# A change to a kernel

A Trainium2 kernel in raw Bass. Each change is traced through the code before it is run; then its result is given, and at the end why.

## The inputs

From the reference program:

~~~python
D_MODEL = 1024
BATCH = 1
SEQ = 256
DEPTH = 2
CHUNK = 64
NORM_EPS = 1e-6
ROPE_BASE = 10000.0
RET_HEADS = 4
RET_DK = 128
RET_DV = 128
RET_QK_W = RET_HEADS * RET_DK
RET_W = RET_HEADS * RET_DV
RET_GN_EPS = 1e-5
RWKV_HEAD = 64
RWKV_HEADS = 8
RWKV_W = RWKV_HEADS * RWKV_HEAD
RWKV_DECAY_LORA = 64
RWKV_AAA_LORA = 64
RWKV_GATE_LORA = 160
RWKV_GN_EPS = 64e-5
RWKV_SPLITS = (RWKV_W, 2 * RWKV_W, 3 * RWKV_W, 3 * RWKV_W + RWKV_DECAY_LORA, 3 * RWKV_W + RWKV_DECAY_LORA + RWKV_AAA_LORA)
RWKV_COLS = 3 * RWKV_W + RWKV_DECAY_LORA + RWKV_AAA_LORA + RWKV_GATE_LORA
MLA_HEADS = 8
MLA_Q_LORA = 256
MLA_KV_LORA = 128
MLA_NOPE = 64
MLA_ROPE = 32
MLA_V = 64
MLA_W = MLA_HEADS * MLA_V
Q_BLOCK = 128
N_BRANCH = 3
BRANCH_W = 512
IN_SIZES = (RET_QK_W, RET_QK_W, RET_W, RET_W, RWKV_COLS, MLA_Q_LORA, MLA_KV_LORA + MLA_ROPE, N_BRANCH * D_MODEL)
IN_SPLITS = tuple(np.cumsum(IN_SIZES)[:-1].tolist())
IN_COLS = sum(IN_SIZES)
D_FF = 2816
N_EXPERTS = 8
TOP_K = 2
~~~

The reference program's inputs, by name, type and shape:

~~~text
x: float32 [1, 256, 1024]
positions: int32 [1, 256]
attn_norm: float32 [2, 1024]
w_in: float32 [2, 1024, 7360]
rwkv_mu: float32 [2, 1824]
rwkv_w0: float32 [2, 512]
rwkv_w2: float32 [2, 64, 512]
rwkv_a0: float32 [2, 512]
rwkv_a2: float32 [2, 64, 512]
rwkv_g2: float32 [2, 160, 512]
rwkv_k_k: float32 [2, 512]
rwkv_k_a: float32 [2, 512]
rwkv_r_k: float32 [2, 8, 64]
rwkv_lnx_w: float32 [2, 512]
mla_q_norm: float32 [2, 256]
mla_w_qb: float32 [2, 256, 768]
mla_kv_norm: float32 [2, 128]
mla_w_kvb: float32 [2, 128, 1024]
w_branch: float32 [2, 3, 512, 1024]
w_o: float32 [2, 1024, 1024]
ffn_norm: float32 [2, 1024]
ffn_w_gate: float32 [1, 1024, 2816]
ffn_w_up: float32 [1, 1024, 2816]
ffn_w_down: float32 [1, 2816, 1024]
moe_router: float32 [1, 1024, 8]
moe_w_gate: float32 [1, 8, 1024, 3584]
moe_w_up: float32 [1, 8, 1024, 3584]
moe_w_down: float32 [1, 8, 3584, 1024]
final_norm: float32 [1024]
~~~

## The kernel

This version passes the check below. Parts that the changes do not touch are left out, as marked.

~~~python
import numpy as np
import concourse.bass as bass
from concourse import mybir
F32 = mybir.dt.float32
I32 = mybir.dt.int32
ALU = mybir.AluOpType
ACT = mybir.ActivationFunctionType
AX = mybir.AxisListType
P = 128
SEQ, D, DEPTH, CHUNK = 256, 1024, 2, 64
T = SEQ // P
KD = D // P
# ... lines 13 to 18 left out
DFF, NE, FE = 2816, 8, 3584
# ... lines 20 to 22 left out
BANKS = 8
SLOT = 4096
F32R = mybir.dt.float32r
HALF = SLOT // 2
# ... lines 27 to 38 left out
CAP = (64, 96)
GROUPS = (2, 3)
GROUP = 32
SEL = CAP[0] + CAP[1]
C_RET, C_RWKV, C_MLA, C_GATE = 0, 2048, 2048 + RWCOLS, 2048 + RWCOLS + MLAC
def constants():
# ... lines 45 to 49 left out
    c["order"] = np.tile(np.array([1e6] + list(range(1, NE))), (P, 1))
    c["rank"] = np.tile(np.array([j // 2 if j % 2 else (NE // 2 - 1 + j // 2 if j else NE - 1) for j in range(NE)]), (P, 1))
    c["base"] = np.tile(np.array([SEL * (j // 2) + CAP[0] * (j % 2) - 1 for j in range(NE)]), (P, 1))
# ... lines 53 to 59 stand in the diff
    strict, incl = sc < tc, sc <= tc
    c["pair_mask"] = np.concatenate([-1.0 * strict, incl, -1.0 * strict, incl], 1)
# ... lines 62 to 89 left out
    return out, np.ascontiguousarray(np.concatenate([v.astype(np.float32) for v in c.values()], 1))
CONST_AT, CONST = constants()
# ... lines 92 to 117 left out
IN_PANELS = [(C_RWKV + 1536, LORA), (C_RWKV, 512), (C_RWKV + 512, 512), (C_RWKV + 1024, 512),
# ... lines 119 to 122 left out
    A, V = "act", "vec"
# ... lines 124 to 173 left out
JOB_AT = {n: i for i, (n, _) in enumerate(JOBS)}
def place_jobs():
    bank_of, before, last = {}, {}, {b: -1 for b in range(BANKS)}
    for k, (name, _) in enumerate(JOBS):
        base, l = name.split(".")
        first, middle, final = (JOB_AT[f"{n}.{l}"] for n in ("mT00", "gt5", "gt11"))
        own = 4 if k <= middle else 2
# ... lines 181 to 184 left out
        last[b] = k
    return bank_of, before
BANK_OF, BEFORE = place_jobs()
PANELS = panels()
PAIRS = NE // 2
FURTHER = 6
ITEMS = NE + FURTHER
# ... lines 192 to 226 stand in the diff
        return 2 * max(m for m in range(n) if table[m] == i) + 2
    earlier = TABLES[:where] if where == BETWEEN else ()
    return 2 * (max(m for m in range(2 * UNITS) if any(i == b[m] for b in (TABLES[BETWEEN], *earlier))) - 2 * UNITS) + 2
def loads_before(where, n):
    table = TABLES[where]
# ... lines 232 to 235 left out
class Own:
    def __init__(self, eng, name, step_sem, freed_sem):
        self.eng, self.name, self.step_sem, self.freed_sem = eng, name, step_sem, freed_sem
        self.count, self.last = {}, None
    def step(self, ins, sem=None):
        sem = sem or self.step_sem
        self.count[id(sem)] = self.count.get(id(sem), 0) + 1
        ins.then_inc(sem, 1)
        self.last = (sem, self.count[id(sem)])
    def free(self, ins, job):
        self.step(ins, self.freed_sem)
        assert JOBS[JOB_AT[job]][1] == self.name
        assert self.count[id(self.freed_sem)] == freed_count(JOB_AT[job], self.name), job
    def settle(self):
        self.eng.wait_ge(*self.last)
class Signals:
    def __init__(self, nc):
        new = nc.alloc_semaphore
# ... lines 254 to 331 left out
        self.route_diff = new("route_diff")
        self.mask_ready = new("mask_ready")
# ... lines 334 to 343 stand in the diff
        self.o_half_used = [new(f"o_half{j}_used") for j in range(2)]
# ... lines 345 to 347 left out
        self.half_done = new("half_done")
        self.gathered = new("gathered")
# ... lines 350 to 354 left out
        self.eht_ready = new("eht_ready")
# ... lines 356 to 361 stand in the diff
        self.scattered = new("scattered")
        self.h_added = new("h_added")
        self.half_sum_ready = new("half_sum_ready")
        self.fin_ready = new("fin_ready")
# ... lines 366 to 372 stand in the diff
        if where is None:
            where = at[0]
            at[0] += size
        return nc.alloc_sbuf_tensor_at(name, shape, dt, offset=where)
# ... lines 377 to 384 left out
    stat = sb("stat", [P, 8, 16])
    den = sb("den", [P, NH, T])
    smax_at = at[0]
    smax = sb("smax", [P, NH, T])
    pos_i = sb("pos_i", [P, T], I32, where=smax_at)
# ... lines 390 to 396 stand in the diff
    h = sb("h", [P, T, D])
    hnT_at = at[0]
    hnT = sb("hnT", [P, KD, SEQ])
    hn_at = at[0]
    hn = sb("hn", [P, T, D])
# ... lines 402 to 405 left out
    E = at[0] + -(at[0] + VEC_COLS * 4) % even
# ... lines 407 to 422 left out
    B = at[0]
# ... lines 424 to 481 left out
    slot_at = [E + 16512, ec_at, ring_half[0][0], B + 24576, pr_at + 16384, E, ring_half[1][0], B + 40960,
               ring_half[2][0], hnT_at]
    slots = [sb(f"slot{i}", [P, 2 * HALF], where=w) for i, w in enumerate(slot_at)]
    assert len(slots) == SLOTS and pr_at + 32768 <= ec_at and hn_at == hnT_at + 8192
    xg_at = cst_at + 1536
# ... lines 487 to 496 stand in the diff
    ehm = sb("ehm", [P, 2, 768], where=ehT_at + 10752)
    squares = sb("squares", [P, D], where=ehT_at)
# ... lines 499 to 501 left out
    def tab(name, shape, dt=F32):
        where = small[0]
        small[0] += -(-int(np.prod(shape[1:])) * 4 // 32) * 32
        return sb(name, shape, dt, where=where)
    rt = tab("rt", [P, 16, T, NE])
    sel4 = tab("sel4", [P, T, 2 * P])
    spos = tab("spos", [P, T, ITEMS])
    comb = tab("comb", [P, T, ITEMS])
    onehot = tab("onehot", [P, NE, NE])
    pick = tab("pick", [P, T, NE, NE])
    pick2 = tab("pick2", [P, T, FURTHER, NE])
    dist = tab("dist", [P, FURTHER, NE])
    owns = tab("owns", [P, FURTHER, NE])
# ... lines 515 to 521 stand in the diff
    lT = sb("lT", [P, T, P], where=B + 6656)
# ... lines 523 to 530 stand in the diff
        o, n = CONST_AT[name]
        return cst[:, o + a:o + (n if b is None else b)]
# ... lines 533 to 537 left out
    def each(ap, n=T):
        return ap.unsqueeze(1).to_broadcast([ap.shape[0], n, ap.shape[1]])
    def wide(ap, n):
        return ap.unsqueeze(len(ap.shape)).to_broadcast(list(ap.shape) + [n])
    psum = nc.alloc_psum_tensor("bank", [P, BANKS * 512], F32)
    banks = [psum[:, 512 * i:512 * i + 512] for i in range(BANKS)]
    TURN = 6 * 512
    s = Signals(nc)
    x_loaded = [nc.alloc_semaphore(f"x{t}_loaded") for t in range(T)]
    unit_loaded = [nc.alloc_semaphore(f"unit{i}_loaded") for i in range(SLOTS)]
# ... lines 548 to 551 left out
    def product(eng, job):
        eng.wait_ge(s.product_ready, JOB_AT[job] + 1)
        return banks[BANK_OF[job]]
    def read_out(eng, job):
        k = JOB_AT[job]
        eng.wait_ge(freed[JOBS[k][1]], freed_count(k, JOBS[k][1]))
    def used_up(n):
        kind, l, j, _ = PANELS[n]
# ... lines 560 to 573 left out
    def in_half_used(eng, l, q):
        if q % 2:
            eng.wait_ge(s.product_ready, JOB_AT[f"in{q // 2}_1.{l}"] + 1)
        else:
            eng.wait_ge(s.i_half_used, NIN // 2 * l + q // 2 + 1)
    def ffn_half_used(eng, q):
        if q < 24 and q % 2:
            eng.wait_ge(s.product_ready, JOB_AT[f"f{'gu'[q // 2 % 2]}{q // 4}1.0"] + 1)
        else:
            eng.wait_ge(s.f_half_used, q // 2 + 1 if q < 24 else q - 24 + 13)
    def g_quarter(l, n, ring=ring):
        return ring[:, PANELS.index(("gate", l, n // 4, 1)) % RING, QUARTER * (n % 4):QUARTER * (n % 4) + QUARTER]
    def g_quarter_used(eng, l, n):
        if n % 4 == 3:
            eng.wait_ge(s.product_ready, JOB_AT[f"gt{n // 4 * 2 + 1}.{l}"] + 1)
        else:
            eng.wait_ge(s.g_used, QUARTERS // 4 * 3 * l + n // 4 * 3 + n % 4 + 1)
    def g_panel_loaded(eng, l, n):
        if n % 4 == 0:
            m = PANELS.index(("gate", l, n // 4, 1))
            eng.wait_ge(slot_loaded[m % RING], panel_loaded(m))
# ... lines 595 to 601 left out
    def done_halves(eng, pair, j, n):
        eng.wait_ge(s.half_done, pair * (2 * HALVES) + (HALVES * j + n))
# ... lines 604 to 607 left out
    def glu_cols(j, k, r):
        n = 256 if r < 3 else P
        at_, width = glu_bank(j, r), GROUPS[k] * n
        both = psum[:, at_:at_ + 2 * width].rearrange("p (g u n) -> p g u n", u=2, n=n)
        return both[:, :, 0, :], both[:, :, 1, :], width
    def glus(eng, pair, n):
        eng.wait_ge(s.glu_ready, pair * 8 + (n + 1))
    def down_parts(j, k, last=False):
        if j and last:
# ... lines 617 to 624 stand in the diff
        return w.rearrange("(p c) n -> p c n", p=P)
# ... lines 626 to 630 left out
    def _(sp):
        sp.dma_start(cst[:, 0:P], const[:, 0:P]).then_inc(s.ident_loaded, 16)
        sp.dma_start(h[:, 0, :], x[0, 0:P, :]).then_inc(x_loaded[0], 16)
        def unit(e, j, u, where, part=slice(0, 2 * HALF), sem=None):
            i = slot_of(where, UNITS * j + u)
            src = moe_units[e, u:u + 1].rearrange("o q (p n) -> p (o q n)", p=P)
            sp.dma_start(slots[i][:, part], src[:, part]).then_inc(sem or unit_loaded[i], 16)
        low, high = slice(0, HALF), slice(HALF, 2 * HALF)
        def first_unit(u, part=slice(0, 2 * HALF)):
            unit(slice(0, 1), 0, u, FIRST, part, s.low_half_loaded[u] if part is low else None)
        for n, (kind, l, j, _) in enumerate(PANELS):
# ... lines 642 to 651 left out
            if n == RING:
# ... lines 653 to 660 stand in the diff
                k = w.shape[0] // P
                dst = slot[:, 0:k * width].rearrange("p (c n) -> p c n", c=k)
                sp.dma_start(dst, rows(w)[:, :, c0:c0 + width]).then_inc(sem, 16)
            if n < 2:
                c0, width = IN_PANELS[j]
                for part, loaded in ((slice(0, 4), s.early_loaded[n]), (slice(4, KD), sem)):
                    sp.dma_start(slot[:, part.start * width:part.stop * width].rearrange("p (c n) -> p c n", c=4),
                                 rows(w_in[l])[:, part, c0:c0 + width]).then_inc(loaded, 16)
# ... lines 669 to 688 left out
            elif kind == "o" and j:
                for part, loaded in ((slice(0, 4), s.o_half_loaded), (slice(4, KD), sem)):
                    sp.dma_start(slot[:, part.start * 512:part.stop * 512].rearrange("p (c n) -> p c n", c=4),
                                 rows(w_o[l])[:, part, 512:1024]).then_inc(loaded, 16)
# ... lines 693 to 716 left out
        first_unit(7, high)
# ... lines 718 to 724 stand in the diff
                first_unit(u, low)
            sp.wait_ge(s.half_done, freed_by(FIRST, u))
            first_unit(u, high if u == SLOTS else slice(0, 2 * HALF))
# ... lines 728 to 734 stand in the diff
                    unit(bass.ds(e, 1), j, u, where, slice(0, HALF))
# ... lines 736 to 757 stand in the diff
                sp.wait_ge(s.fin_ready, 2 * t + u + 1)
                sp.dma_start(out[0, t * P:(t + 1) * P, cols], fin[:, t, cols]).then_inc(s.out_stored, 16)
        sp.wait_ge(s.out_stored, 16 * 2 * T)
    @block.gpsimd
    def _(pool):
# ... lines 763 to 765 left out
        pool.dma_start(router[:], moe_router[0].rearrange("(c p) n -> p c n", p=P)).then_inc(s.router_loaded, 16)
        own = Own(pool, "pool", s.pool_step, None)
        G = nc.gpsimd
# ... lines 769 to 778 left out
        for l in range(DEPTH):
# ... lines 780 to 815 left out
            for n in range(4, 16):
# ... lines 817 to 821 left out
                G.tensor_copy(g_hi[G_PLACE[n]][:], g_quarter(l, n)).then_inc(s.pool_g_hi_ready, 1)
            for n in range(6):
                pool.wait_ge(s.k_hi_ready, 8 * l + n + 1)
                G.tensor_tensor(k_quarter(l, n, ring_lo)[0], k_quarter(l, n)[0], k_hi_of(l, n)[:].bitcast(F32),
                                ALU.subtract).then_inc(s.k_lo_ready, 1)
# ... lines 827 to 830 left out
        for p in range(4):
            part = slice(GROUP * p, GROUP * p + GROUP)
            pool.wait_ge(s.router_wide, p + 1)
            G.tensor_copy(fold[part, :], cst[part, GROUP * p:GROUP * p + NE]).then_inc(s.router_wide, 1)
        pool.wait_ge(s.router_wide, 5)
# ... lines 836 to 857 stand in the diff
        A = nc.scalar
# ... lines 859 to 864 left out
        def copy_out(job, dst, cols=None, rows_=P, scale=1.0):
# ... lines 866 to 1177 left out
        def gathered_out(k):
            act.wait_ge(s.gathered, 2 * k + 1)
            o = CAP[0] * k
            for c in range(4):
                A.activation(xg[:, c, o:o + CAP[k]], psum[:, TURN + P * c:TURN + P * c + CAP[k]], ACT.Copy,
                             scale=gains[:, 1, 1, c:c + 1]).then_inc(s.act_xg_ready, 1)
        def pair_out(pair):
            act.wait_ge(s.gathered, pair * 3 + 5)
            for c in range(3):
                A.activation(xg[:, c, :], psum[:, SEL * c:SEL * c + SEL], ACT.Copy,
                             scale=gains[:, 1, 1, c:c + 1]).then_inc(s.act_xg_ready, 1)
# ... lines 1189 to 1193 left out
        A.activation(den[:, 0, 0:1], C("ident", 0, 1), ACT.Silu).then_inc(s.ey_ready, 1)
        def turn_of_two(pair, first, last):
            for j in range(2):
                k = kind_of(j, last)
                for r in range(ROUNDS):
                    gate_, _, width = glu_cols(j, k, r)
                    done_halves(act, pair, j, round_end(r))
                    glus(act, pair, 4 * j + r)
                    A.activation(by_group(esg[:, 0:width], r), gate_, ACT.Silu).then_inc(s.silu_ready, 1)
# ... lines 1203 to 1216 stand in the diff
                    n = 256 * GROUPS[k]
                    A.activation(ey[:, 0:n], psum[:, 1536 * j:1536 * j + n], ACT.Copy).then_inc(s.ey_ready, 1)
        turn_of_two(0, True, False)
        act.wait_ge(s.pairs_ready, 1)
        last_pair = act.value_load(pairs_of[0:1, 0:1], min_val=PAIRS - 1, max_val=ITEMS // 2 - 1)
# ... lines 1222 to 1224 left out
        A.activation(den[:, 0, 0:1], C("ident", 0, 1), ACT.Sqrt)
        for t in range(T):
            for u in range(2):
                act.wait_ge(s.h_added, 2 * t + u + 1)
                part = t, slice(512 * u, 512 * u + 512)
                own.step(A.activation(hn[:, part[0], part[1]], h[:, part[0], part[1]], ACT.Square, scale=D ** -0.5,
                                      accum_out=stat[:, 7, t:t + 1] if u else factor(4, t)), s.half_sum_ready)
        for t in range(T):
            norm_root(4, t)
    @block.tensor
    def _(pe):
        M, TR = nc.tensor.matmul, nc.tensor.transpose
        ident = C("ident")
# ... lines 1238 to 1257 left out
        def transpose_rows(job, src, t, u, blocks=False):
            b = bank(job)
            for i in range(4):
                n = 4 * u + i
                cols = slice(n * P, n * P + P) if blocks else slice(n, D, KD)
# ... lines 1263 to 1269 left out
        def project(job, lhs, slot, k, width, t, c0=0, row=None, half_used=None):
# ... lines 1271 to 1284 left out
        def keep_on(dst, n):
            for _ in range(n):
                M(dst[:, 0:128], ident, ident, start=True, stop=True)
# ... lines 1288 to 1310 left out
        for l in range(DEPTH):
# ... lines 1312 to 1508 left out
            for t in range(T):
# ... lines 1510 to 1667 left out
                (last[1] or last[0]).then_inc(s.product_ready, 2)
# ... lines 1669 to 1727 left out
            if l == 0:
# ... lines 1729 to 1768 left out
                for j in range(6):
# ... lines 1770 to 1777 left out
                    for r, t in order:
                        q = 24 + 2 * j + r
                        ffn_split(q)
                        lo, _ = ffn_half(q, ring_lo)
# ... lines 1782 to 1804 left out
        b_idle = banks[7]
# ... lines 1806 to 1816 left out
        keep_on(b_idle, 2)
# ... lines 1818 to 1824 stand in the diff
        keep_on(b_idle, 2)
        def first_gather(t):
            for c in range(KD):
                ins = M(psum[:, TURN + P * c:TURN + P * c + P], h[:, t, c * P:c * P + P], sel[:, t, 0:P],
                        start=t == 0 and c % 4 == 0, stop=t == 1 and c % 4 == 3, skip_group_check=True)
                if t and c % 4 == 3:
                    ins.then_inc(s.gathered, 1)
# ... lines 1832 to 1843 left out
        def gather(k):
            width = CAP[k]
            for c in range(KD):
                to = TURN + P * c
# ... lines 1848 to 1850 left out
                if c % 4 == 3:
                    ins.then_inc(s.gathered, 1)
        def gather_pair():
            for c in range(KD):
                to = 512 * (c // 3) + SEL * (c % 3)
                for t in range(T):
                    ins = M(psum[:, to:to + SEL], h[:, t, c * P:c * P + P], sel[:, t, :], start=t == 0, stop=t == T - 1)
                if c in (2, 5, 7):
                    ins.then_inc(s.gathered, 1)
        def gathered_tokens(pair, j):
# ... lines 1861 to 1863 left out
                    pe.wait_ge(s.vec_xg_ready, j + 1)
# ... lines 1865 to 1870 stand in the diff
            pe.wait_ge(s.eht_ready, pair * 8 + (4 * j + r + 1))
            for g in range(GROUPS[k]):
                part = psum[:, TURN + width * g:TURN + width * g + width].rearrange("p (q n k) -> p n q k", q=4, k=GROUP)
                for n in range(width // P):
                    at_ = width * g + P * n
                    ins = TR(part[:, n], ehm[:, r % 2, at_:at_ + P], ident)
            ins.then_inc(s.turned, 1)
        def turn_of_two(pair, first, last):
            for j in range(2):
# ... lines 1880 to 1892 left out
                for r in range(ROUNDS):
                    base, chunks_ = glu_bank(j, r), 1 if r < 3 else 2
                    width = 512 // chunks_
                    if r == 0 and j:
# ... lines 1897 to 1902 stand in the diff
                        w = half(8 * r + m).rearrange("p (c q n) -> p c q n", c=chunks_, q=4)
# ... lines 1904 to 1907 left out
                        for c in range(chunks_):
                            x = chunks_ * m + c
                            for i in range(GROUPS[k]):
                                o = CAP[0] * k + GROUP * i
                                to = base + width * i
                                for p in range(4):
                                    ins = M(psum[GROUP * p:GROUP * p + GROUP, to:to + width], xg[:, x, o:o + GROUP],
                                            w[:, c, p, :], start=x == 0 and to % 512 == 0, stop=x == KD - 1,
                                            skip_group_check=True)
# ... lines 1917 to 1927 stand in the diff
                        if x % 8 == 0:
                            pe.wait_ge(s.eht_ready, pair * 8 + (4 * j + x // 8 + 2))
                        for parts in down_parts(j, k, last):
                            for to, i, o, c0, n in parts:
                                ins = M(psum[to:to + GROUP, o:o + n], ehT[:, x, GROUP * i:GROUP * i + GROUP],
                                        w[:, c, c0:c0 + n], start=x == 0, stop=x == 27, skip_group_check=True)
# ... lines 1934 to 1939 stand in the diff
                        pe.wait_ge(s.sel_ready, pair + 3)
# ... lines 1941 to 1951 left out
        for pair in range(STRAIGHT):
            turn_of_two(pair, pair == 0, False)
        pe.wait_ge(s.pairs_ready, 1)
        last_pair = pe.value_load(pairs_of[0:1, 0:1], min_val=PAIRS - 1, max_val=ITEMS // 2 - 1)
        with nc.Fori(STRAIGHT, last_pair, engines=bass.OrderedEngineSet([pe.engine]), hint_back_edge=True) as pair:
# ... lines 1957 to 1959 left out
        for t in range(T):
            for g in range(2):
                if t == 0:
                    pe.wait_ge((s.act_last_ready, s.vec_last_ready)[g], 1)
                for p in range(4):
                    part = slice(GROUP * p, GROUP * p + GROUP)
# ... lines 1966 to 1969 left out
    def _(dve):
        own = Own(dve, "vec", s.vec_step, s.freed_vec)
        V = nc.vector
        step, settle, free = own.step, own.settle, own.free
        def tt(out_, a, b, op):
            return V.tensor_tensor(out_, a, b, op)
# ... lines 1976 to 1989 left out
        def group_variance(y, squares, c0, width, eps, beside=None):
# ... lines 1991 to 2468 left out
        R = lambda i: rt[:, i, :, :]
# ... lines 2470 to 2485 left out
        e8 = lambda i: eight[:, i, :]
        square = lambda a: a.unsqueeze(1).to_broadcast([P, NE, NE])
        by_tile = lambda a: a.unsqueeze(1).to_broadcast([P, T] + list(a.shape[1:]))
        by_item = lambda a, n: a.unsqueeze(2).to_broadcast([P, T, n, NE])
        stt = V.scalar_tensor_tensor
        ts = V.tensor_scalar
# ... lines 2492 to 2496 left out
        def gathered_out(k):
            dve.wait_ge(s.gathered, 2 * k + 2)
            o = CAP[0] * k
            tt(xg[:, 4:KD, o:o + CAP[k]], banks[7].rearrange("p (c n) -> p c n", c=4)[:, :, 0:CAP[k]],
               wide(gains[:, 1, 1, 4:KD], CAP[k]), ALU.mult).then_inc(s.vec_xg_ready, 1)
        def pair_out(pair):
            for u, (c0, n) in enumerate(((3, 3), (6, 2))):
                dve.wait_ge(s.gathered, pair * 3 + (6 + u))
                tt(xg[:, c0:c0 + n, :], banks[1 + u][:, 0:n * SEL].rearrange("p (c n) -> p c n", c=n),
                   wide(gains[:, 1, 1, c0:c0 + n], SEL), ALU.mult).then_inc(s.vec_xg_ready, 1)
        gathered_out(0)
        b = product(dve, "count.1")
        step(stt(out=e8(1), in0=b[:, 0:NE], scalar=8.0, in1=C("order"), op0=ALU.mult, op1=ALU.subtract))
# ... lines 2510 to 2521 left out
        column = lambda a, i: a[:].rearrange("p t i -> p (t i)")[:, i]
# ... lines 2523 to 2545 left out
        step(V.tensor_copy(pairs_of[0:1, 0:2], it_f[0:1, 0:2]), s.pairs_ready)
# ... lines 2547 to 2552 stand in the diff
        step(V.reduce_sum(e8(7), pick[:, 0], AX.X))
# ... lines 2554 to 2568 left out
        own_tokens = spos[:, :, 0:NE]
# ... lines 2570 to 2582 left out
        def shares():
# ... lines 2584 to 2597 left out
            step(V.reduce_sum(comb[:, :, 0:NE], pick[:], AX.X))
            settle()
# ... lines 2600 to 2662 stand in the diff
                V.tensor_copy(weight[:, t:t + 1], column(comb, at_))
                ins = ts(sel4[:, t, :].rearrange("p (g q k) -> p g q k", g=2, q=4),
                         C("slots", 0, CAP[0]).rearrange("p (g k) -> p g k", g=2).unsqueeze(2)
                         .to_broadcast([P, 2, 4, GROUP]), column(spos, at_), None, ALU.is_equal)
            ins.then_inc(s.last_sel_ready, 1)
# ... lines 2668 to 2673 stand in the diff
                    tt(by_group(ehm[:, r % 2, 0:width], r), up, by_group(esg[:, 0:width], r), ALU.mult).then_inc(s.glu_ready, 1)
                    if r == 1 and j and last:
                        last_item(pair)
                    elif r == 1 and j:
                        for n in range(2):
                            ins = select(n, lambda t: column(spos, bass.ds(pair * 2 + (n + 2 + ITEMS * t), 1)))
# ... lines 2680 to 2685 stand in the diff
                    V.tensor_copy(ehT[:, 8 * r:8 * r + n, 0:tokens].rearrange("p c (g k) -> p g c k", k=GROUP),
                                  psum[:, TURN:TURN + n * tokens].rearrange("p (g c k) -> p g c k", c=n, k=GROUP))\
                        .then_inc(s.eht_ready, 1)
                    if first and j == 0:
                        if r == 0:
# ... lines 2691 to 2703 stand in the diff
                    gathered_out(1)
        turn_of_two(0, True, False)
        settle()
        last_pair = dve.value_load(pairs_of[0:1, 0:1], min_val=PAIRS - 1, max_val=ITEMS // 2 - 1)
        with dve.Fori(1, last_pair) as pair:
# ... lines 2709 to 2723 stand in the diff
            step(V.tensor_scalar(factor(4, t), factor(4, t), stat[:, 7, t:t + 1], EPS, ALU.add, ALU.add), s.var_ready)
        for t in range(T):
            norm_factor(4, t)
            settle()
            for u in range(2):
                cols = slice(512 * u, 512 * u + 512)
# ... lines 2730 to 2735 left out
def gain_columns(attn_norm, ffn_norm, mla_q_norm, mla_kv_norm):
    cols = []
# ... lines 2738 to 2743 left out
def expert_units(gate, up, down):
# ... lines 2745 to 2749 left out
    parts = [of(r, 1024 if r < 3 else 512) for r in range(ROUNDS)]
    parts.append(down.reshape(NE, 7, 4, P, D).transpose(0, 1, 3, 2, 4).reshape(NE, 7, 2 * P * HALF))
    return np.ascontiguousarray(np.concatenate(parts, 1))
def kernel(**inputs):
# ... lines 2754 to 2756 left out
    arrays, args = {}, []
    for name in _INS:
# ... lines 2759 to 2764 left out
        arrays[f"{name}_dram"] = a
# ... lines 2766 to 2773 stand in the diff
    return r.results[0]["out_dram"]
~~~

## The check

Each version is built for the chip and then run in the instruction-level simulator with its race detector on. The run must end, and the outputs must be finite and agree with the reference within bounds. A version can fail by a data race, a semaphore race, a deadlock, NaN or inf, wrong values, a read of memory that it has not written, or a refusal by the build. The simulator fills memory that was never written with NaN and refuses most reads of bytes that still belong to an earlier tile. The race detector takes semaphore waits and drains, with what follows from them, as order. Queue order serves between TensorE's matmuls and transposes, except in the row-tile case below; on another engine it does not order a compute instruction's write after an earlier compute instruction's read, whatever the distance. It also counts as data races, when nothing orders them, two engines on one PSUM bank and 32-partition quadrant, reads included; two matmuls from different row tiles of one tiling mode into one bank and quadrant; and two Pool instructions in which different Q7 cores both read or both write the same 16 partitions, the cores being counted from each operand's start partition. A wait on an engine's compute instruction covers its earlier compute instructions. Most reads of SBUF or PSUM bytes last written under another tensor's name are refused, padding included.

## Change 1, to the kernel above

~~~diff
--- before.py
+++ after.py
@@ -53,7 +53,7 @@
     c["caps"] = np.tile(np.array([CAP[j % 2] for j in range(NE)]), (P, 1))
     c["experts"] = np.tile(np.arange(NE, dtype=np.float64), (P, 1))
     c["earlier"] = np.tile((np.arange(NE)[None, :] < np.arange(NE)[:, None]).reshape(1, -1), (P, 1))
-    c["unit"] = np.ones((P, 4))
+    c["lane"] = np.stack([GROUP * g + i % GROUP + 1 for g in range(4)], 1)
     c["chunk_upto"] = (s <= t) & same
     c["chunk_sel"] = np.stack([i < CHUNK, i >= CHUNK], 1)
     sc, tc = s % CHUNK, np.arange(CHUNK)[None, :]
@@ -192,35 +192,25 @@
 HALVES = 42
 UNITS = 21
 SLOTS = 10
-OFTEN = [[0, 8, 17, 25, 34], [4, 12, 21, 29, 38]]
+KEPT = 9
+STEADY = list(range(KEPT)) * 3 + [0, 2, 3, 4, 5, 6, 7, 1, 8, 2, 3, 4, 5, 6, 7]
 ROUNDS = 4
 STRAIGHT = 2
-ZERO_ROW = SEL * ITEMS // 2
-EY_ROWS = ZERO_ROW + 32
-ALWAYS_STORED = SEL * (PAIRS - 1)
 def round_end(r):
     return 8 * r + 8 if r < 3 else 28
 def freed_count(k, eng):
     return sum(e == eng for _, e in JOBS[:k + 1])
 def slot_tables():
-    opening, steady = [n % SLOTS for n in range(2 * UNITS)], []
-    for n in range(2 * UNITS):
-        often = [i for i in range(2) if n in OFTEN[i]]
-        steady.append(SLOTS - 2 + often[0] if often else sum(i < SLOTS - 2 for i in steady) % (SLOTS - 2))
-    name = {i: opening[2 * UNITS - SLOTS + n] for n, i in enumerate(dict.fromkeys(steady))}
-    steady = [name[i] for i in steady]
-    oldest = sorted(range(SLOTS), key=lambda i: max(n for n in range(2 * UNITS) if steady[n] == i))
-    return opening, steady, [oldest[n % SLOTS] for n in range(2 * UNITS)]
+    opening = [n if n < SLOTS else (n - SLOTS) % KEPT for n in range(2 * UNITS)]
+    oldest = lambda table: sorted(range(KEPT), key=lambda i: max(n for n in range(2 * UNITS) if table[n] == i))
+    steady = [oldest(opening)[i] for i in STEADY]
+    return opening, steady, [oldest(steady)[n % KEPT] for n in range(2 * UNITS)]
 IN_HALVES = (0, 1, 2, 3, 6, 7, SLOTS)
 FIRST, BETWEEN, LAST = range(3)
 TABLES = slot_tables()
-LAST_USE = {i: max(n for n in range(2 * UNITS) if TABLES[LAST][n] == i) for i in range(SLOTS)}
-BACK_SLOT, GAIN_SLOT = sorted(LAST_USE, key=lambda i: LAST_USE[i])[:2]
 def slot_of(where, n):
     return TABLES[where][n]
 def freed_by(where, n):
-    if where == FIRST:
-        return 2 * (n - SLOTS + 1)
     table = TABLES[where]
     i = table[n]
     if i in table[:n]:
@@ -334,10 +324,6 @@
         self.items_ready = new("items_ready")
         self.sel_ready = new("sel_ready")
         self.early_sel_ready = new("early_sel_ready")
-        self.ey_stored = new("ey_stored")
-        self.place_ready = new("place_ready")
-        self.index_ready = new("index_ready")
-        self.back_loaded = new("back_loaded")
         self.pairs_ready = new("pairs_ready")
         self.low_half_loaded = {u: new(f"low_half{u}_loaded") for u in IN_HALVES}
         self.branch_half_used = new("branch_half_used")
@@ -356,6 +342,12 @@
         self.ey_ready = new("ey_ready")
         self.last_sel_ready = new("last_sel_ready")
         self.sel_turned = new("sel_turned")
+        self.cur_ready = new("cur_ready")
+        self.row_ready = new("row_ready")
+        self.rows_ready = new("rows_ready")
+        self.rows_scattered = new("rows_scattered")
+        self.acc_step = new("acc_step")
+        self.rows_added = new("rows_added")
         self.selT_ready = new("selT_ready")
         self.act_last_ready = new("act_last_ready")
         self.vec_last_ready = new("vec_last_ready")
@@ -366,7 +358,7 @@
         self.router_wide = new("router_wide")
 def build(nc, x, positions, all_gains, w_in, rwkv_mu, rwkv_w0, rwkv_w2, rwkv_a0, rwkv_a2, rwkv_g2, rwkv_k_k,
           rwkv_k_a, rwkv_r_k, rwkv_lnx_w, mla_w_qb, mla_w_kvb, w_branch, w_o,
-          ffn_w_gate, ffn_w_up, ffn_w_down, moe_router, moe_units, final_norm, const, zeros, out):
+          ffn_w_gate, ffn_w_up, ffn_w_down, moe_router, moe_units, final_norm, const, out):
     at = [-(-int(nc.sbuf_base) // 64) * 64]
     def sb(name, shape, dt=F32, where=None):
         size = -(-int(np.prod(shape[1:])) * 4 // 32) * 32
@@ -390,7 +382,6 @@
     pos_f = sb("pos_f", [P, T], where=smax_at + 32)
     decay_end = sb("decay_end", [P, T, 4, 2])
     router = sb("router", [P, KD, NE])
-    place_of = sb("place_of", [P, 2 * T], I32, where=smax_at)
     spare = sb("spare", [P, 1])
     even = 512
     at[0] = -(-at[0] // even) * even
@@ -487,10 +478,12 @@
     xg = sb("xg", [P, KD, SEL], where=xg_at)
     ey = sb("ey", [P, 768], where=xg_at + KD * SEL * 4)
     sel = sb("sel", [P, T, SEL], where=cosT_at)
-    selT = sb("selT", [P, 2, SEQ], where=slot_at[GAIN_SLOT])
-    fgain = sb("fgain", [P, D], where=slot_at[GAIN_SLOT] + 4096)
+    assert slot_at[SLOTS - 1] == hnT_at
+    acc = sb("acc", [P, T, D], where=hnT_at)
+    selT = sb("selT", [P, 3, SEQ], where=hn_at)
+    fgain = sb("fgain", [P, D], where=hn_at + 4096)
     gain_rows = sb("gain_rows", [KD, P], where=pr_at + 32768)
-    assert CONST_AT["unit"][0] * 4 + 16 <= 1536 and 1536 + KD * SEL * 4 <= CONST_AT["ones"][0] * 4
+    assert CONST_AT["lane"][0] * 4 + 16 <= 1536 and 1536 + KD * SEL * 4 <= CONST_AT["ones"][0] * 4
     assert 1536 + KD * SEL * 4 + 3072 <= CONST.shape[1] * 4 and pr_at + 32768 + 512 <= ec_at
     ehT_at = ec_at + 16384
     ehT = sb("ehT", [P, 28, max(CAP)], where=ehT_at)
@@ -515,7 +508,7 @@
     left = tab("left", [P, FURTHER, NE])
     eight = tab("eight", [P, 16, NE])
     it_f = tab("it_f", [P, 16])
-    place_f = tab("place_f", [P, 2, 2 * T])
+    cur = tab("cur", [P, T])
     weight = tab("weight", [P, T])
     wide_router = sb("wide_router", [P, KD, GROUP], where=B + 5120)
     fold = sb("fold", [P, NE], where=B + 6144)
@@ -523,8 +516,6 @@
     items = tab("items", [1, 16], I32)
     pairs_of = tab("pairs_of", [1, 4], I32)
     assert small[0] <= B + 24576, (small[0], B)
-    ey_rows = nc.dram_tensor("ey_rows", [EY_ROWS, D], F32, kind="Internal").ap()
-    back = [sb(f"back{j}", [P, T, D], where=slot_at[BACK_SLOT] + 8192 * j) for j in range(2)]
     fin = sb("fin", [P, T, D], where=ehT_at)
     assert B + 53248 + 4096 <= int(nc.sbuf_usable_end), (B, int(nc.sbuf_usable_end))
     def C(name, a=0, b=None):
@@ -617,8 +608,12 @@
             return [[(GROUP * p, g, 1536 + 512 * g, 256 * p, 256) for p in range(4)] for g in range(2)]
         parts = [(GROUP * (2 * g + c), g, 1536 * j, 512 * c, 512) for g in range(2) for c in range(2)]
         return [parts] + [[(GROUP * p, 2, 1536 * j + 512, 256 * p, 256) for p in range(4)]] * (GROUPS[k] > 2)
-    def ey_free(eng, pair, j, last):
-        eng.wait_ge(s.ey_stored, pair * 192 + ((128 if last else 64) * j + 16))
+    def scatter_banks(j):
+        return [1536 * (1 - j) + 512 * i for i in range(3)] + [TURN]
+    def events(j, last):
+        return 3 if j == 0 or last else 2
+    def rows_free(eng, pair, j, last):
+        eng.wait_ge(s.rows_scattered, pair * 5 + (5 + last if j else 3))
     def panel_loaded(n):
         return 16 * sum(PANELS[m][3] for m in range(n + 1) if m % RING == n % RING)
     def rows(w):
@@ -653,8 +648,6 @@
                 sp.dma_start(cst[:, P:], const[:, P:]).then_inc(s.const_loaded, 16)
             if n >= RING:
                 sp.wait_ge(*used_up(n - RING))
-            if n == PANELS.index(("gate", 0, 3, 1)):
-                sp.dma_start(ey_rows[ALWAYS_STORED:EY_ROWS, :], zeros[:, :]).then_inc(s.ey_stored, 16)
             slot = ring[:, n % RING, :]
             sem = slot_loaded[n % RING]
             def cols(w, c0, width):
@@ -718,7 +711,6 @@
         first_unit(8)
         sp.wait_ge(s.product_ready, JOB_AT["router1.1"] + 1)
         first_unit(9)
-        sp.wait_ge(s.ey_stored, 16)
         for u in range(SLOTS, UNITS):
             if u == SLOTS:
                 sp.wait_ge(s.half_done, freed_by(FIRST, u) - 1)
@@ -728,7 +720,7 @@
         sp.wait_ge(s.pairs_ready, 1)
         sp.wait_ge(s.items_ready, 1)
         sp_last = sp.value_load(pairs_of[0:1, 0:1], min_val=PAIRS - 1, max_val=ITEMS // 2 - 1)
-        def item_units(e, pair, j, where, stored, last=False):
+        def item_units(e, pair, j, where, last=False):
             for u in range(UNITS):
                 sp.wait_ge(s.half_done, pair * (2 * HALVES) + freed_by(where, UNITS * j + u))
                 if last and u == UNITS - 1:
@@ -736,22 +728,15 @@
                     unit(bass.ds(e, 1), j, u, where, slice(HALF, 2 * HALF), s.last_half_loaded)
                 else:
                     unit(bass.ds(e, 1), j, u, where)
-                if u == 7:
-                    row, k = stored
-                    sp.wait_ge(s.ey_ready, pair * 2 + (j + 1))
-                    for b, parts in enumerate(down_parts(0, k)):
-                        for to, i, _, c0, n in parts:
-                            sp.dma_start(ey_rows[bass.ds(row + GROUP * i, GROUP), c0:c0 + n],
-                                         ey[to:to + GROUP, 512 * b:512 * b + n]).then_inc(s.ey_stored, 16)
         def item_id(i):
             return sp.value_load(items[0:1, bass.ds(i, 1)], min_val=0, max_val=NE - 1)
         middle = sp.value_load(pairs_of[0:1, 1:2], min_val=PAIRS - 2, max_val=ITEMS // 2 - 2)
-        item_units(item_id(1), 0, 1, FIRST, (0, 0))
+        item_units(item_id(1), 0, 1, FIRST)
         with sp.Fori(0, middle) as n:
-            item_units(item_id(n * 2 + 2), n + 1, 0, BETWEEN, (n * SEL + CAP[0], 1))
-            item_units(item_id(n * 2 + 3), n + 1, 1, BETWEEN, (n * SEL + SEL, 0))
-        item_units(item_id(middle * 2 + 3), middle + 1, 0, LAST, (middle * SEL + CAP[0], 1))
-        item_units(item_id(sp_last * 2), sp_last, 1, LAST, (sp_last * SEL + CAP[0], 1), True)
+            item_units(item_id(n * 2 + 2), n + 1, 0, BETWEEN)
+            item_units(item_id(n * 2 + 3), n + 1, 1, BETWEEN)
+        item_units(item_id(middle * 2 + 3), middle + 1, 0, LAST)
+        item_units(item_id(sp_last * 2), sp_last, 1, LAST, True)
         for t in range(T):
             for u in range(2):
                 cols = slice(512 * u, 512 * u + 512)
@@ -836,22 +821,6 @@
         G.tensor_copy(wide_router[:, :, 0:NE], router[:]).then_inc(s.router_wide, 1)
         read_out(pool, "o11.1")
         pool.dma_start(gain_rows[:], final_norm.rearrange("(r n) -> r n", r=KD)).then_inc(s.fgain_loaded, 16)
-        pool.wait_ge(s.pairs_ready, 1)
-        last_pair = pool.value_load(pairs_of[0:1, 0:1], min_val=PAIRS - 1, max_val=ITEMS // 2 - 1)
-        pool.wait_ge(s.gathered, last_pair * 3 + 4)
-        pool.wait_ge(s.half_done, last_pair * (2 * HALVES) + (2 * LAST_USE[BACK_SLOT] + 2))
-        pool.wait_ge(s.place_ready, 1)
-        pool.wait_ge(s.ey_stored, last_pair * 192 + (128 + 16))
-        chosen = place_f[:, 0, :]
-        placed = place_f[:, 1, :]
-        G.tensor_tensor(placed, chosen, C("unit"), ALU.mult).then_inc(s.index_ready, 1)
-        pool.wait_ge(s.index_ready, 1)
-        G.tensor_copy(place_of[:], placed).then_inc(s.index_ready, 1)
-        pool.wait_ge(s.index_ready, 2)
-        for j in range(2):
-            for t in range(T):
-                pool.indirect_dma_start(back[j][:, t, :], None, ey_rows[:, :], bass.IndirectOffsetOnAxis(
-                    ap=place_of[:, T * j + t:T * j + t + 1], axis=0)).then_inc(s.back_loaded, 16)
     @block.scalar
     def _(act):
         own = Own(act, "act", s.act_step, s.freed_act)
@@ -1203,14 +1172,15 @@
                 if j and last:
                     act.wait_ge(s.sel_turned, 1)
                     A.activation(fgain[:], psum[:, 512:512 + D], ACT.Copy)
-                    A.activation(selT[:].rearrange("p g n -> p (g n)"), psum[:, 0:2 * SEQ], ACT.Copy)\
+                    A.activation(selT[:, 0:2, :].rearrange("p g n -> p (g n)"), psum[:, 0:2 * SEQ], ACT.Copy)\
                         .then_inc(s.selT_ready, 1)
                 elif j:
                     pair_out(pair)
                 elif first:
                     gathered_out(1)
                 done_halves(act, pair, j, HALVES)
-                ey_free(act, pair, j, last)
+                if j or not first:
+                    rows_free(act, pair, j, last)
                 if j and last:
                     A.activation(ey[:, 0:256], banks[3][:, 0:256], ACT.Copy).then_inc(s.act_last_ready, 1)
                 else:
@@ -1818,7 +1788,7 @@
         router_sums(1)
         m0, m1_ = rt[:, 8, 0, :], rt[:, 8, 1, :]
         b, b1 = bank("rank0.1"), bank("rank1.1")
-        keep_on(b_idle, 1)
+        M(b_idle[:, 0:128], ident, ident, start=True, stop=True).then_inc(s.rows_scattered, 3)
         pe.wait_ge(s.mask_ready, 1)
         done(M(b[:, 0:NE], C("upto"), m0, start=True, stop=True))
         M(b1[:, 0:NE], C("ones"), m0, start=True, stop=False)
@@ -1865,6 +1835,25 @@
             elif j == 0:
                 pe.wait_ge(s.act_xg_ready, pair * 3 + 8)
                 pe.wait_ge(s.vec_xg_ready, pair * 2 + 2)
+        def scatter(pair, j, i, last):
+            if i == 0:
+                pe.wait_ge(s.rows_ready, pair * 2 + j)
+                pe.wait_ge(s.ey_ready, pair * 2 + (j + 1))
+            pe.wait_ge(s.rows_added, pair * 5 + (3 * j + i))
+            for p, to in enumerate(scatter_banks(j)):
+                part = slice(GROUP * p, GROUP * p + GROUP)
+                if i < T:
+                    ins = M(psum[:, to:to + 512], selT[part, p // 2, P * i:P * i + P], ey[part, 0:512], start=True, stop=True)
+                for t in range(T if i == T else 0):
+                    ins = M(psum[:, to + 256 * t:to + 256 * t + 256], selT[part, 2, P * t:P * t + P], ey[part, 512:768],
+                            start=True, stop=True, skip_group_check=True)
+            ins.then_inc(s.rows_scattered, 1)
+        def spread_slots(pair, j):
+            pe.wait_ge(s.cur_ready, pair * 2 + (j + 1))
+            for t in range(T):
+                ins = M(psum[:, TURN + 512 + P * t:TURN + 512 + P * t + P], cur[:, t:t + 1].to_broadcast([P, P]), ident,
+                        start=True, stop=True)
+            ins.then_inc(s.row_ready, 1)
         def turn(pair, j, k, r):
             width = 256 if r < 3 else P
             glus(pe, pair, 4 * j + r + 1)
@@ -1897,6 +1886,8 @@
                         glus(pe, pair, 4)
                     elif r == 1:
                         pe.wait_ge(s.ey_ready, pair * 2 + (j + 1))
+                        if j or not first:
+                            pe.wait_ge(s.rows_added, pair * 5 + (3 * j + events(j, last)))
                     elif r > 1:
                         glus(pe, pair, 4 * j + r - 1)
                     for m in range(KD // chunks_):
@@ -1917,11 +1908,15 @@
                         ins.then_inc(s.half_done, 1)
                         if r in (1, 2) and m == 3 or r == 3 and m == 1:
                             turn(pair, j, k, r - 1)
+                        if r == 0 and m in (1, 3, 5)[:events(j, last)] and (j or not first):
+                            scatter(pair, j, m // 2, last)
                 glus(pe, pair, 4 * j + 3)
                 for m in range(14):
                     q = 28 + m
                     if m == 3:
                         turn(pair, j, k, 3)
+                        if not (j and last):
+                            spread_slots(pair, j)
                     w = half(q).rearrange("p (c n) -> p c n", c=2)
                     for c in range(2):
                         x = 2 * m + c
@@ -1934,6 +1929,7 @@
                     ins.then_inc(s.half_done, 1)
                     if m == 5 and j == 0 and first:
                         pe.wait_ge(s.eht_ready, 5)
+                        pe.wait_ge(s.rows_ready, 1)
                         pe.wait_ge(s.sel_ready, 2)
                         gather(1)
                     if m == 5 and j and not last:
@@ -2547,6 +2543,8 @@
         step(ts(it_f[:, 2:3], it_f[:, 0:1], 2.0, None, ALU.mult))
         V.tensor_copy(it_f[:, 5:6], C("ident", 0, 1)).then_inc(s.glu_ready, 1)
         V.tensor_copy(it_f[:, 6:7], C("ident", 0, 1)).then_inc(s.eht_ready, 1)
+        V.tensor_copy(it_f[:, 7:8], C("ident", 0, 1)).then_inc(s.rows_added, 3)
+        V.tensor_copy(it_f[:, 8:9], C("ident", 0, 1)).then_inc(s.acc_step, 2)
         step(tt(pick[:, 0], C("earlier").rearrange("p (e f) -> p e f", e=NE), square(e8(4)), ALU.mult))
         step(ts(e8(8), e8(4), -0.5, None, ALU.add))
         settle()
@@ -2600,63 +2598,37 @@
             step(tt(pick2[:], by_tile(owns[:]), by_item(comb[:, :, 0:NE], FURTHER), ALU.mult))
             settle()
             step(V.reduce_sum(comb[:, :, NE:ITEMS], pick2[:], AX.X))
-        def places():
-            step(tt(R(9), own_tokens, each(C("caps")), ALU.subtract))
-            step(tt(R(15), own_tokens, each(C("base")), ALU.add))
-            settle()
-            step(ts(R(10), R(9), 0.5, None, ALU.is_gt))
-            step(ts(R(11), R(9), 64.5, None, ALU.is_gt))
-            settle()
-            step(stt(out=R(11), in0=R(9), scalar=128.5, in1=R(11), op0=ALU.is_gt, op1=ALU.add))
-            settle()
-            step(tt(R(12), R(11), each(e8(7)), ALU.add))
-            step(stt(out=R(14), in0=R(11), scalar=-64.0, in1=R(9), op0=ALU.mult, op1=ALU.add))
-            settle()
-            step(ts(R(13), R(12), 1.5, None, ALU.is_gt))
-            step(stt(out=R(14), in0=R(12), scalar=float(CAP[0]), in1=R(14), op0=ALU.mult, op1=ALU.add))
-            settle()
-            step(stt(out=R(13), in0=R(12), scalar=3.5, in1=R(13), op0=ALU.is_gt, op1=ALU.add))
-            step(ts(R(14), R(14), float(SEL * NE // 2 - 1), None, ALU.add))
-            settle()
-            step(stt(out=R(14), in0=R(13), scalar=float(SEL - 2 * CAP[0]), in1=R(14), op0=ALU.mult, op1=ALU.add))
-            step(ts(R(12), R(12), float(NE), None, ALU.add))
-            settle()
-            step(tt(R(14), R(14), R(15), ALU.subtract))
-            step(tt(R(12), R(12), each(C("experts")), ALU.subtract))
-            settle()
-            step(tt(R(14), R(14), R(10), ALU.mult))
-            step(tt(R(12), R(12), R(10), ALU.mult))
-            settle()
-            step(tt(R(15), R(15), R(14), ALU.add))
-            step(tt(R(12), R(12), each(C("experts")), ALU.add))
-            settle()
-        def places_of_two():
-            step(ts(R(12), R(12), it_f[:, 2:3], None, ALU.is_equal))
-            step(ts(R(15), R(15), -float(ZERO_ROW), None, ALU.add))
-            settle()
-            step(ts(R(12), R(12), -1.0, 1.0, ALU.mult, ALU.add))
-            settle()
-            step(tt(R(15), R(15), R(12), ALU.mult))
-            settle()
-            step(ts(R(15), R(15), float(ZERO_ROW), None, ALU.add))
-            for i in range(2):
-                step(ts(R(13), R(4), float(i), None, ALU.is_equal))
-                settle()
-                step(tt(pick[:], by_tile(onehot[:]), by_item(R(13), NE), ALU.mult))
-                settle()
-                step(V.reduce_sum(R(14), pick[:], AX.X))
-                settle()
-                step(tt(R(14), R(14), R(15), ALU.mult))
-                settle()
-                step(V.reduce_sum(place_f[:, 0, T * i:T * i + T], R(14), AX.X), s.place_ready if i else None)
-        def add_back(n):
-            j, t = divmod(n, T)
-            if n == 0:
-                dve.wait_ge(s.back_loaded, 16 * 2 * T)
-            if n == T:
-                settle()
-            step(stt(out=h[:, t, :], in0=back[j][:, t, :], scalar=stat[:, 6, T * (1 - j) + t:T * (1 - j) + t + 1],
-                     in1=h[:, t, :], op0=ALU.mult, op1=ALU.add))
+        def add_rows(pair, j, last):
+            banks_ = scatter_banks(j)
+            for i in range(events(j, last)):
+                dve.wait_ge(s.rows_scattered, pair * 5 + (3 * j + i + 1))
+                for p in range(4 if i < T else 0):
+                    g, c = divmod(p, 2)
+                    if g and not c:
+                        dve.wait_ge(s.acc_step, pair * 4 + (2 * j + i + 1))
+                    cols = slice(512 * c, 512 * c + 512)
+                    ins = stt(out=acc[:, i, cols], in0=psum[:, banks_[p]:banks_[p] + 512], scalar=weight[:, i:i + 1],
+                              in1=(h if not g and j and isinstance(pair, int) and pair == 0 else acc)[:, i, cols],
+                              op0=ALU.mult, op1=ALU.add)
+                    if p == 1:
+                        ins.then_inc(s.acc_step, 1)
+                for p in range(4 if i == T else 0):
+                    for t in range(T):
+                        cols = slice(256 * p, 256 * p + 256)
+                        ins = stt(out=acc[:, t, cols], in0=psum[:, banks_[p] + 256 * t:banks_[p] + 256 * t + 256],
+                                  scalar=weight[:, t:t + 1], in1=acc[:, t, cols], op0=ALU.mult, op1=ALU.add)
+                ins.then_inc(s.rows_added, 1)
+        def this_item(pair, j):
+            for t in range(T):
+                at_ = bass.ds(pair * 2 + (j + ITEMS * t), 1)
+                V.tensor_copy(weight[:, t:t + 1], column(comb, at_))
+                ins = V.tensor_copy(cur[:, t:t + 1], column(spos, at_))
+            ins.then_inc(s.cur_ready, 1)
+        def slot_rows(pair, j, k):
+            dve.wait_ge(s.row_ready, pair * 2 + (j + 1))
+            for g in range(GROUPS[k]):
+                ins = ts(selT[:, g, :], psum[:, TURN + 512:TURN + 512 + SEQ], C("lane", g, g + 1), None, ALU.is_equal)
+            ins.then_inc(s.rows_ready, 1)
         def last_item(pair):
             for t in range(T):
                 at_ = bass.ds(pair * 2 + ITEMS * t, 1)
@@ -2668,6 +2640,8 @@
         def turn_of_two(pair, first, last):
             for j in range(2):
                 k = kind_of(j, last)
+                if j or not first:
+                    add_rows(pair, j, last)
                 for r in range(ROUNDS):
                     _, up, width = glu_cols(j, k, r)
                     dve.wait_ge(s.silu_ready, pair * 8 + (4 * j + r + 1))
@@ -2680,6 +2654,10 @@
                         ins.then_inc(s.sel_ready, 1)
                     elif r == 1 and first:
                         select(1, lambda t: spos[:, t, 1:2]).then_inc(s.sel_ready, 1)
+                    if r == 2 and not (j and last):
+                        if first and j == 0:
+                            settle()
+                        this_item(pair, j)
                     dve.wait_ge(s.turned, pair * 8 + (4 * j + r + 1))
                     n = 8 if r < 3 else 4
                     tokens = GROUP * GROUPS[k]
@@ -2691,13 +2669,10 @@
                             further_places()
                         elif r == 1:
                             shares()
-                        elif r == 2:
-                            places()
-                        else:
-                            places_of_two()
+                if not (j and last):
+                    slot_rows(pair, j, k)
                 if j and last:
-                    for n in range(2 * T):
-                        add_back(n)
+                    pass
                 elif j:
                     pair_out(pair)
                 elif first:
@@ -2709,15 +2684,16 @@
             turn_of_two(pair, False, False)
         turn_of_two(last_pair, False, True)
         done_halves(dve, last_pair, 1, HALVES)
-        ey_free(dve, last_pair, 1, True)
+        rows_free(dve, last_pair, 1, True)
         settle()
         V.tensor_copy(ey[:, 256:512], banks[4][:, 0:256]).then_inc(s.vec_last_ready, 1)
         for t in range(T):
             dve.wait_ge(s.scattered, t + 1)
             for u in range(2):
                 hs = h[:, t, 512 * u:512 * u + 512].rearrange("p (q n) -> p q n", q=2)
+                sums = acc[:, t, 512 * u:512 * u + 512].rearrange("p (q n) -> p q n", q=2)
                 of_item = psum[:, 2048 * t + 1024 * u:2048 * t + 1024 * u + 1024].rearrange("p (q n) -> p q n", q=2)[:, :, 0:256]
-                stt(out=hs, in0=of_item, scalar=weight[:, t:t + 1], in1=hs, op0=ALU.mult, op1=ALU.add)\
+                stt(out=hs, in0=of_item, scalar=weight[:, t:t + 1], in1=sums, op0=ALU.mult, op1=ALU.add)\
                     .then_inc(s.h_added, 1)
         for t in range(T):
             dve.wait_ge(s.half_sum_ready, T + t + 1)
@@ -2766,8 +2742,6 @@
         args.append(nc.dram_tensor(f"{name}_dram", a.shape, mybir.dt.from_np(a.dtype), kind="ExternalInput").ap())
     arrays["const_dram"] = CONST
     args.append(nc.dram_tensor("const_dram", CONST.shape, F32, kind="ExternalInput").ap())
-    arrays["zeros_dram"] = np.zeros((EY_ROWS - ALWAYS_STORED, D), np.float32)
-    args.append(nc.dram_tensor("zeros_dram", (EY_ROWS - ALWAYS_STORED, D), F32, kind="ExternalInput").ap())
     args.append(nc.dram_tensor("out_dram", (1, SEQ, D), F32, kind="ExternalOutput").ap())
     build(nc, *args)
     r = run_bass_kernel_spmd(nc, [arrays], core_ids=[0])
~~~

### Trace

1. The diff, in order.
- `lane` replaces `unit`, both 4 columns.
- The slot tables keep 9 of 10 slots after the opening. `ZERO_ROW`, `BACK_SLOT` and `GAIN_SLOT` go.
- Semaphores `cur_ready`, `row_ready`, `rows_ready`, `rows_scattered`, `acc_step`, `rows_added` replace the DRAM ones.
- `acc` lies at `hnT_at`, `selT` at `hn_at`, `fgain` at `hn_at + 4096`. `cur` replaces `place_f`.
- `scatter_banks`, `events`, `rows_free` are new; SP's stores and Pool's gathers go.
- ACT waits `rows_free` before `ey`. PE gains `scatter` and `spread_slots`; DVE gains `add_rows`, `this_item`, `slot_rows`. The final sums read `acc`.

2. Slot tables. Opening gives n=0..9 slots 0..9, then (n-10)%9, so slot 9 serves only unit 9 of item 0. `STEADY` has 27+15 = 42 entries over 9 names. `freed_by(FIRST, 10)`: slot 0 was last at n=0, so 2·0+2 = 2, the old number. n=19 is slot 0 again, last at n=10, so 22. The waits follow the tables.

3. When is slot 9 free for `acc` and `selT`? Its halves 18 and 19 are read by PE in round 2 of item 0. The first `selT` write is `slot_rows(0,0)`, after `dve.wait_ge(s.row_ready, 1)`, incremented by PE at down half m==3, later in PE's order. `acc` is first written after `rows_scattered` 4. Both closed.

4. Counts of `rows_scattered`. The PE matmul gives 3. Pair 0, j=1 adds 2: 5. Pair 1: j=0 makes 8, j=1 makes 10. Last pair L: 5L+3, then 5L+6. `rows_free` asks 5·pair+3, +5, or +6 when last, and matches. `rows_added` starts at 3 as well: PE's event i waits 5·pair+3j+i. For pair 0, j=1, i=0 that is 3, met at once; i=1 needs 4, from DVE's first event. `acc_step` starts at 2 and gains 2 in pair 0 and 4 in each later pair; pair 0, j=1, i=0 waits 3, after p==1. No cycle appears: DVE enters `add_rows` at the start of the turn, needing only the scatters, while the scatters need `ey_ready` and `rows_ready` of the item before.

5. Layout of `scatter`. `down_parts(0,k)` places group g, column half c on partitions 32·(2g+c), and group 2 at 32p with columns 256p. The matmul takes `selT[part, p // 2, ...]` with `ey[part, 0:512]` into one bank per p, so four row tiles never share a bank: for j=1 banks 0,1,2,6 and for j=0 banks 3,4,5,6. `add_rows` reads p as g=p//2, column half p%2. These agree. `start=True` twice in one bank for i==2 clears bits, not data, and nothing accumulates there; the Trainium skill's PSUM page says so.

6. Does `weight` get overwritten while `add_rows` still reads it? `this_item` runs at r==2. Before it DVE waited for `turned` of round 0, which PE issues in round 1, after `pe.wait_ge(s.rows_added, pair * 5 + (3 * j + events(j, last)))`. The reads are complete, so this closes. `last_item` at r==1 follows the same `turned`. `cur` is rewritten only after the earlier `row_ready`.

7. Bank 7 in `spread_slots`: `turn` of round 3 has already waited for `eht_ready` of round 2, and its own width is 3·128 = 384, inside bank 6. The later `gather(1)` into banks 6 and 7 now waits `rows_ready` 1. Closed. The placement `glu_bank` for round 0 is left out and is not judged.

8. Initial data: `shares` fills `comb` at r==1 and `settle()` precedes `this_item(0,0)`. The first `add_rows` takes `h` for g==0, so `acc` is never read unwritten: for g==1, `acc_step` orders the read.

9. `fgain` and its new home. `hn` is `[P, T, D]`, T=2, D=1024, fp32: 8192 bytes per partition. `hn[:, 0, :]` is `hn_at` to +4096; `hn[:, 1, :]` is `hn_at + 4096` to +8192. `fgain` is `[P, D]`, 4096 bytes, at `hn_at + 4096`: exactly `hn[:, 1, :]`. Is `hn` still written after ACT fills `fgain`? The end of ACT's stream is untouched: `own.step(A.activation(hn[:, part[0], part[1]], h[:, part[0], part[1]], ACT.Square, ...), s.half_sum_ready)`, for t=0,1 and u=0,1. At t=1 both halves write squares over all of `fgain`.

10. Was that overlap already there? The old `GAIN_SLOT` is the second earliest last use. The old opening's last ten entries are slots 2..9,0,1. Steady labels in first-seen order are 8,0,1,2,9,3,4,5,6,7, so label 0 is slot 3, label 1 slot 4, label 8 slot 2, label 2 slot 5. Last steady uses are 32, 33, 34, 35 for labels 0, 1, 8, 2, so `oldest` begins 3,4,2,5. In LAST, indices 2 and 3 end at n=32 and 33, which gives `BACK_SLOT` 2 and `GAIN_SLOT` 5, at `E`. The old `fgain` lay away from `hn`; the overlap is new.

11. Who reads `fgain` afterwards? ACT writes it in the last pair's `turn_of_two`. DVE's stream between that and the finish is printed: the last copy, `h_added` sums from `acc`, the waits on `half_sum_ready` 3 and 4, `norm_factor(4, t)`, then the per-half loop over `cols`. The body of that loop, which must produce `fin` with the final gain, is left out; no printed line reads `fgain` earlier. Any use there follows `half_sum_ready` 4, after all four Squares.

12. Race or refused read? The waits order DVE after every Square, and `h_added` descends from the last pair's `selT_ready` chain, so ACT's two writes are ordered too. The bytes are simply last written under `hn`'s name, while the reader names `fgain`. The stated check refuses such a read; without it the output would be scaled by squares of `h` instead of gains. `selT` under `hn[:, 0, :]` is harmless, since its last PE read precedes `h_added`.

13. Weighing. Counts, banks and WAR orders of the row scatter close on the printed lines. The `fgain` clobber occurs on every schedule, at the very end, whatever the routing. The forecast is a refused read of `fgain` in the final normalisation, its bytes belonging to `hn`. Wrong values would be the second form, if the refusal did not come first; an unseen bank conflict is the smaller remaining risk.

Verdict before the run: it reads memory that it has not written, or goes out of bounds (chance of passing: 4 in 100).

### Result

The version failed with a data race.

~~~text
RaceCondition: Single-core race (core 0)
WRITE(hn_63) without proper synchronization with prior op READ(selT_162) which is PE instruction #8581, but this WRITE is only synchronized with PE instructions through #8580.
Prior Instruction I-12895 :  PE Matmult out=[dt.float32@bank_set+2048:[[4096, 128], [1, 256]]] in=[dt.float32@ey_159_set:[[768, 32], [1, 256]], dt.float32@selT_162_set+128:[[768, 32], [1, 128]]] start_tensor_calc=True stop_tensor_calc=False tile_size=(32, 128) tile_position=(0, 0) 
Current Instruction I-2799 : ACT Activation wait:S[h_added]>=1 out=[dt.float32@hn_63_set:[[2048, 128], [1, 512]], dt.float32@stat_53_set+8:[[128, 128], [1, 1]]] in=[dt.float32@h_61_set:[[2048, 128], [1, 512]], 0, 0.03125, 0] func=ActivationFunctionType.Square  update:S[half_sum_ready]++1
  F
~~~

## Trying a fix

The message has ACT's Square writing `hn[:, 0, 0:512]` after `h_added` 1 while PE may still read `selT` at +128, for output at bank offset 2048: the t=1 part of the final scatter. DVE's first `h_added` needs only `scattered` 1, the t=0 part. The change put `selT` at `hn_at`, and `selT[:, 0:2, :]` fills exactly those 2048 bytes, so step 12's claim that the last read precedes `h_added` is false. The same slip hits `fgain`: it equals `hn[:, 1, :]`, which both t=1 Squares overwrite before its likely use in the final loop. A repair can keep the Squares off both. Their elementwise output is scratch; `acc[:, t, cols]` is dead once the matching `h_added` arrives, so redirecting there cures both without a new wait.

~~~diff
--- before.py
+++ after.py
@@ -1198,5 +1198,5 @@
                 act.wait_ge(s.h_added, 2 * t + u + 1)
                 part = t, slice(512 * u, 512 * u + 512)
-                own.step(A.activation(hn[:, part[0], part[1]], h[:, part[0], part[1]], ACT.Square, scale=D ** -0.5,
+                own.step(A.activation(acc[:, part[0], part[1]], h[:, part[0], part[1]], ACT.Square, scale=D ** -0.5,
                                       accum_out=stat[:, 7, t:t + 1] if u else factor(4, t)), s.half_sum_ready)
         for t in range(T):
~~~

Square (t, u) waits `h_added` 2t+u+1, raised by the very DVE sum that last reads the same half of `acc`. Later sums read other halves, so none sees squares. `selT` and `fgain` then keep their bytes to the end, and no count or space total changes. The risk is a left-out line that expects `hn` there, or a fault later in the tail that the race hid. Everything before the final scatter appears to have run cleanly, so a pass is likely. Chance of passing: 88 in 100.

The patched version gave wrong values.

~~~text
output 0 (1, 256, 1024): relative error 1.447e-01 (under 2e-2 is asked for); farthest at (0, 30, 136): -0.007892896421253681 for -1.502475619316101
~~~

### A second try, on top of the first

The race on `hn` is gone; the run now ends, and wrong values that it hid show: relative error 1.447e-01, farthest at token 30. In the last pair the items are swapped. SP loads `item_id(middle * 2 + 3)` for pair `middle + 1`, j=0, and `item_id(sp_last * 2)` for j=1; `last_item` likewise takes column `pair * 2` at j=1. With `middle` at `sp_last - 1`, as their bounds suggest, j=0 runs item 2L+1. The change's `this_item(pair, j)` takes column 2L there, so that item's rows are scattered by another item's slots and scaled by its shares. It must take column 2L+1. The item's parity is its kind, as `CAP[j % 2]` shows, and `k = kind_of(j, last)` already stands in the turn: likely j, swapped when last.

~~~diff
--- before.py
+++ after.py
@@ -2658,5 +2658,5 @@
                         if first and j == 0:
                             settle()
-                        this_item(pair, j)
+                        this_item(pair, k)
                     dve.wait_ge(s.turned, pair * 8 + (4 * j + r + 1))
                     n = 8 if r < 3 else 4
~~~

`this_item` uses its second argument only for the column, so no semaphore count moves. In ordinary turns k should equal j, leaving them unchanged; in the last pair k is 1 at j=0, giving column 2L+1 for both `weight` and `cur`. The three row groups already match a capacity of 96. The risks are that `kind_of`, whose body is left out, differs, or that a second arithmetic slip adds to the same error. The swap alone explains a partial error, so a pass is likely. Chance of passing: 90 in 100.

The patched version passed the check.

The passing check confirms both hunks together; no run tested the item hunk alone, and the patched version was not run on a chip. The patch cures both faults, adds no wait and keeps the row scatter in PSUM and `acc`; an `act` Square now depends on `acc` being dead, which the printed lines show. That the squares and `fgain` are used as supposed, and that `kind_of` swaps the last pair, were guesses at left-out lines. No run showed the `fgain` clobber itself.

## Why change 1 failed

The deciding rule for the race is the stated check: waits, with what follows from them, are order. A wait on PE's t=0 matmuls covers PE's earlier instructions and none of its later ones. The same Square stood in the passing kernel, where `selT` lay at `slot_at[GAIN_SLOT]`, slot 5 at `E`, away from `hn`. On a chip the hazard is real: the Trainium skill's architecture page says engines run in parallel and meet only through semaphores. How often the timing would lose was not run.

The rule for the wrong values is that the weights and slot numbers of a turn must be those of the item whose units SP loaded for it. No order is missing there, so the race detector has nothing to report. Before the change the removed store in the last call took `(sp_last * SEL + CAP[0], 1)`, the rows of the odd item, for the result of the turn before. The swap was thus written into the row address.

The trace in hindsight. Step 12 went wrong: "`selT` under `hn[:, 0, :]` is harmless, since its last PE read precedes `h_added`". It treated `h_added` as one event. DVE raises it to 1 and 2 after `scattered` 1, and to 3 and 4 after `scattered` 2. ACT's first wait, `2 * t + u + 1`, is 1, which says nothing about PE's t=1 reads. Step 13's ranking, which names no race on `selT`, falls with it. The other orders in step 12, DVE after every Square and ACT's `fgain` copy before its Squares, are not what failed.

The `fgain` overlap of step 9 is right by the addresses, but the first run stopped before the t=1 squares. The patched version lacks it, since the squares no longer go to `hn`.

Step 6 checked only when `this_item` runs, never which item it takes. The removed store address shows that the odd item runs at j=0 of the last pair, while `pair * 2 + (j + ITEMS * t)` picks the even one. The wrong values after the first try, and the pass after the second, bear this out.

To carry over. When a buffer is moved under another that a later loop rewrites tile by tile, take the exact semaphore values that stand before each write and check that they, with what follows from them, cover every read on another engine of the bytes that the write replaces. Here the first write already covers bytes that the last tile's matmuls read. When a turn looks up its item by index, check that index against the loads of the last turn as well.
